# A change to a kernel

A Trainium2 kernel in raw Bass. Each change is traced through the code before it is run; then its result is given, and at the end why.

## The inputs

From the reference program:

~~~python
D_MODEL = 1024
BATCH = 1
SEQ = 512
DEPTH = 2
N_MIXERS = 4
D_FF = 2816
NORM_EPS = 1e-6
N_SUBLAYERS = 3
N_ADA = 3 * N_SUBLAYERS
POOL_WINDOWS = (2, 4, 8, 16)
POOL_GROUP = D_MODEL // len(POOL_WINDOWS)
POOL_MAX_W = max(POOL_WINDOWS)
FOX_HEADS = 16
FOX_HEAD_DIM = D_MODEL // FOX_HEADS
FOX_BLOCK = 128
S5_GROUP = 16
S5_GROUPS = D_MODEL // S5_GROUP
S5_STATE = 64
S5_DT_MIN = 1e-3
S5_DT_MAX = 1e-1
CONV_WIDTH = 3
LAYERS_PER_MIXER = tuple(len(range(m, DEPTH, N_MIXERS)) for m in range(N_MIXERS))
N_BRANCH = 4
BRANCH_WIDTH = 256
MLA_HEADS = 4
MLA_Q_LORA = 384
MLA_KV_LORA = 128
MLA_NOPE = 64
MLA_ROPE = 32
MLA_V = 64
FNET_GROUPS = 4
FNET_GROUP_DIM = 64
DIFF_HEADS = 4
DIFF_HEAD_DIM = 32
HGRN_HEADS = 4
HGRN_KEY_DIM = 64
HGRN_VAL_DIM = 64
HGRN_CHUNK = 64
D_FF_2 = -(-8 * D_MODEL // (3 * 256)) * 256
ROPE_THETA = 10000.0
Q_BLOCK = 128
EPS = 1e-6
IN_TOTAL = sum(IN_WIDTHS)
_drawn_inputs = setup_inputs
def setup_inputs(seed=0):
    out = dict(first_inputs(seed))
    for name, value in second_inputs(seed + 1).items():
        if name != "x":
            out[name + "_2"] = value
    return out
def setup_inputs(seed=0):
    import zlib
    import numpy as np
    out = dict(_drawn_inputs(seed))
    spreads = {}
    factors = {'norm_g': 3.896,
     'pool_scale': 3.194,
     'fox_q_gain': 8.0,
     'fox_k_gain': 8.0,
     'ln_mix_2': 3.004,
     'mla_g_qa_2': 8.0,
     'mla_g_kva_2': 8.0,
     'mla_g_qn_2': 8.0,
     'mla_g_kn_2': 8.0,
     'diff_g_qn_2': 8.0,
     'diff_g_kn_2': 8.0,
     'diff_g_sub_2': 33.15,
     'hgrn_g_on_2': 30.564,
     'ln_ffn_2': 4.047,
     'diff_lk2_2': 3.165}
    for name, (base, spread) in spreads.items():
        noise = np.random.default_rng([zlib.crc32(name.encode()), seed]).standard_normal(out[name].shape)
        drawn = base * np.exp(spread * noise) if base else spread * noise
        out[name] = jnp.asarray(drawn.astype(out[name].dtype))
    for name, factor in factors.items():
        out[name] = (out[name] * factor).astype(out[name].dtype)
    return out
~~~

## The kernel

This version passes the check below. Parts that the changes do not touch are left out, as marked.

~~~python
from contextlib import ExitStack
import numpy as np
import concourse.bass as bass
from concourse import mybir
F32 = mybir.dt.float32
F32R = mybir.dt.float32r
BF16 = mybir.dt.bfloat16
U8 = mybir.dt.uint8
ALU = mybir.AluOpType
ACT = mybir.ActivationFunctionType
AX = mybir.AxisListType
P = 128
S = 512
# ... lines 14 to 23 left out
ADA_COLS = 512
# ... lines 25 to 38 left out
VEC, NVEC = vec_columns()
# ... lines 40 to 48 left out
        self.vec = 0
        self.z = 0
        self.square = 0
        self.item = 0
# ... lines 53 to 55 left out
        self.qk = 0
        self.turn = 0
        self.split_o = 0
        self.part = 0
        self.rot = 0
# ... lines 61 to 65 left out
def build(nc, A, out):
    ctx = ExitStack()
    with ctx:
        def sem(name):
            return ctx.enter_context(nc.semaphore(name))
# ... lines 71 to 106 left out
        sg = at("sg", [P, 2 * S], F32, "pairs")
# ... lines 108 to 117 left out
        vec = small("vec", NVEC)
        consts = small("consts", NCONST)
        ident, ones, blk64, blk32, rot32, rot96, mask = (
# ... lines 121 to 125 left out
        sgain = small("sgain", 8)
# ... lines 127 to 140 left out
        bank = [ctx.enter_context(nc.psum_tensor(f"bank{i}", [P, S], F32)) for i in range(8)]
# ... lines 142 to 181 left out
        z_ready = sem("z_ready")
# ... lines 183 to 191 left out
        gnormed = sem("gnormed")
# ... lines 193 to 196 left out
        turned = sem("turned")
# ... lines 198 to 207 left out
        v_turned = sem("v_turned")
        v_ready = sem("v_ready")
        cum_ready = sem("cum_ready")
        part_done = sem("part_done")
        mix_loaded = [sem(f"mix_loaded{i}") for i in range(2)]
        rope_loaded = sem("rope_loaded")
# ... lines 214 to 219 stand in the diff
        split_ready = sem("split_ready")
        hinit_ready = sem("hinit_ready")
        hkeys_ready = sem("hkeys_ready")
        hfac_ready = sem("hfac_ready")
        hscored = sem("hscored")
        hcopied = sem("hcopied")
# ... lines 226 to 238 left out
        def chunk(t, i, n=1):
            if isinstance(i, int):
                return t[:, i * S:(i + n) * S]
            return t[:, bass.ds(i * S, n * S)]
# ... lines 243 to 264 left out
        def rbuf(i, rows):
            return chunk((sg, prod)[i % 4 // 2], i % 2)[0:rows]
        def wk(i, m=1):
            return work[:, i * S:(i + m) * S]
        def rk(i):
            return work_r[:, i * S:(i + 1) * S]
# ... lines 271 to 306 left out
        def fox_high(kind, c):
            return rk((FOX_QH if kind == "q" else FOX_KH) + c % 2)
        def fox_low(kind, c):
            return rk(FOX_AT[kind] + c % 2)
        fox_cum_parts = rk(FOX_CUM + 1)
# ... lines 312 to 316 left out
        def branch_out(e, c):
            first = 4 * ((e + 1) % 2)
            return chunk(o_parts, first + c), chunk(o_parts, first + 2 + c)
# ... lines 320 to 328 left out
        MLA_UQ, MLA_UKV, MLA_Q, MLA_K, MLA_V, MLA_P = 14, 17, 5, 9, 18, 20
        DIFF_V, DIFF_ROPE, DIFF_O, DIFF_P = 6, 8, 10, 12
        H_Q, H_I, H_F, H_G, H_V, H_K, H_B, H_T, H_SUM, H_OUT = 0, 2, 4, 8, 10, 12, 16, 20, 26, 12
        def ex(i, m=1):
            return extra[:, i * S:(i + m) * S]
        rope_m = (ex(4), ex(5))
        rope_d = (wk(DIFF_ROPE), wk(DIFF_ROPE + 1))
# ... lines 336 to 340 left out
            return range(0, 3), range(3, min(6, n_blocks)), range(min(6, n_blocks), n_blocks)
        def token_rows(first, t):
            return wk(first + t // 2)[:, (t % 2) * 256:(t % 2) * 256 + 256]
        def mla_norms(l):
            qa, kva = VEC["mla_g_qa"] + 3 * l, VEC["mla_g_kva"] + l
            return [dict(srcs=[wk(0), wk(1), wk(2)], ones=ones, rows=P, scale=1.0 / 384,
# ... lines 347 to 360 stand in the diff
            return dict(heads=heads, p=lambda h, a: wk(MLA_P + 4 * (h % 2), 4), pt=lambda kc: ex(kc),
                        split=lambda c: branch_out(1, c), plain=None)
        def diff_norms(l):
            kn = vec[:, VEC["diff_kn"] + l:VEC["diff_kn"] + l + 1]
            return [dict(srcs=[wk(c)], ones=blk32, rows=P, scale=1.0 / 32,
                         outs=[(wk(c), wk(c), sgain[:, 2:3] if c < 2 else kn)]) for c in range(4)]
        diff_hi = (rk(4), rk(5), extra_r[:, 4 * S:5 * S], extra_r[:, 5 * S:6 * S])
        diff_ropes = dict(chunks=[wk(c) for c in range(4)], splits=[(wk(c), diff_hi[c], rk(c)) for c in range(4)],
                         rot=rot32, cos=rope_d[0], sin=rope_d[1], rows=P)
        def diff_attention():
            def rows(m):
                return slice((m % 4) * 32, (m % 4) * 32 + 32)
            def parts_of(c, m):
                return diff_hi[c][rows(m)], rk(c)[rows(m)]
            heads = [dict(maps=[(parts_of(m // 4, m), parts_of(2 + m // 4, m)) for m in (2 * h, 2 * h + 1)],
                          v=[token_rows(DIFF_V, t)[:, h * 64:(h + 1) * 64] for t in range(TB)]) for h in range(4)]
            return dict(heads=heads, p=lambda h, a: wk(DIFF_P + 8 * (h % 2) + 4 * a, 4),
                        pt=lambda kc: ex(kc), split=None, plain=lambda c: wk(DIFF_O + c), neglam=neglam[:, 0:1])
        diff_sub_norms = [dict(srcs=[wk(DIFF_O + c)], ones=blk64, rows=P, scale=1.0 / 64,
                               outs=[(wk(DIFF_O + c), wk(DIFF_O + c), sgain[:, 3:4])]) for c in range(2)]
        def hgrn_norms(l):
            g = vec[:, VEC["hgrn_on"] + l:VEC["hgrn_on"] + l + 1]
            return [dict(srcs=[wk(H_OUT + c)], ones=blk64, rows=P, scale=1.0 / 64,
                         outs=[(wk(H_OUT + c), wk(H_OUT + c), g)]) for c in range(2)]
# ... lines 385 to 445 left out
        def _(sp):
            n = Tally()
            def load(src, rel, i=0, per=STAGES, shape=None):
# ... lines 449 to 455 left out
                sp.dma_start(dst, src.rearrange("(k p) c -> p k c", p=P)).then_inc(w_loaded[slot], 16)
            def ada_load(m, v, back=0):
# ... lines 458 to 465 left out
                src = rows[:, col:col + ADA_COLS] if isinstance(v, int) else rows[:, bass.ds(col, ADA_COLS)]
                sp.dma_start(ada_slot(m), src).then_inc(ada_loaded[m % ADA_SLOTS], 16)
            def ffn(i):
# ... lines 469 to 495 left out
                def step_out(j):
                    for c in range(12):
                        k0, k = DOWN_K[c % 3]
                        col = j * (4 * P) + (c // 3) * P
                        src = w_out[k0 * P:(k0 + k) * P]
# ... lines 501 to 509 left out
            def branch_load(l, f):
# ... lines 511 to 514 left out
                src = A["w_branch_2"][l, BRANCHES[f // DC]][:, d * P:(d + 1) * P]
                sp.dma_start(branch_slot(wb_raw, g).rearrange("p (k c) -> p k c", k=2),
                             src.rearrange("(k p) c -> p k c", p=P)).then_inc(wb_loaded[g % 2], 16)
            def load_tables(l):
                sp.wait_ge(x_written, DC * n.norm)
                for src, dst in [(A["dft_seq"][0], wk(FNET_SEQ, 4)), (A["dft_seq"][1], wk(FNET_SEQ + 4, 4)),
# ... lines 521 to 523 left out
                    sp.dma_start(dst, src.rearrange("(k p) c -> p k c", p=P)).then_inc(mix_loaded[l], 16)
                for i in range(2):
                    sp.dma_start(rope_m[i][0:96], A["rope_m"][i]).then_inc(mix_loaded[l], 16)
# ... lines 527 to 565 left out
        def _(pool):
            n = Tally()
            def add_squares():
                if n.norm == N_NORMS:
                    return
                for d in range(DC - 1):
                    e = (DC - 1) * n.norm + d
                    pool.wait_ge(sq_ready, n.xchunk + d + 1)
                    if d == 0:
                        if n.norm:
                            pool.wait_ge(stat_ready, n.norm)
                        nc.gpsimd.tensor_copy(ssum[:], chunk(sq, d % 2)).then_inc(ss_added, 1)
                    else:
                        pool.wait_ge(ss_added, e)
                        nc.gpsimd.tensor_tensor(ssum[:], ssum[:], chunk(sq, d % 2), ALU.add).then_inc(ss_added, 1)
# ... lines 581 to 593 left out
        def _(act):
            n = Tally()
            def convert(rel, i=0, per=STAGES):
# ... lines 597 to 606 left out
                nc.scalar.activation(weights(u, per * i)[0], stage[:, slot * WORDS:(slot + 1) * WORDS],
                                     ACT.Copy).then_inc(w_hi_ready, 1)
            def squares(d, i=0, per=0):
# ... lines 610 to 625 left out
                nc.scalar.activation(chunk(sq, d % 2), chunk(x, d + per * i), ACT.Square).then_inc(sq_ready, 1)
# ... lines 627 to 633 left out
            def shifted(high, k, shift):
# ... lines 635 to 643 left out
                nc.scalar.activation(high, chunk(sg, k % 2), ACT.Identity, bias=bias).then_inc(h_hi_ready, 1)
# ... lines 645 to 675 left out
            def split_high(ready, count, src, hi):
                act.wait_ge(ready, count)
                nc.scalar.activation(hi, src, ACT.Copy).then_inc(qk_hi_ready, 1)
# ... lines 679 to 707 left out
            def roots(items):
                table("natural_log_exp_and_others")
                for g in range(0, len(items), 4):
                    group = items[g:g + 4]
                    for k, it in enumerate(group):
                        n.square += len(it["srcs"])
                        act.wait_ge(gsum_done, n.square)
                        if n.item + k >= 4:
                            act.wait_ge(gnormed, n.item + k - 3)
# ... lines 717 to 719 left out
                    for k, it in enumerate(group):
                        r = rbuf(n.item + k, it["rows"])
                        act.wait_ge(gln_ready, n.item + k + 1)
                        nc.scalar.activation(r, r, ACT.Exp, scale=-0.5).then_inc(grstd_ready, 1)
                    n.item += len(group)
            def split_roped(r, first, last):
                for src, hi, _ in r["splits"][first:last]:
                    n.rot += 1
                    split_high(roped, n.rot, src, hi)
            def attention(at_, fills, tail=False):
                heads = at_["heads"]
                mp = len(heads[0]["maps"])
                def exps(h, blocks):
                    for k in blocks:
# ... lines 734 to 736 left out
                        if h >= 2 and k == 0:
                            act.wait_ge(turned, n.turn + 4 * (h - 1))
# ... lines 739 to 742 left out
                def copies(h, kcs):
                    for kc in kcs:
                        t = n.turn + 4 * h + kc
                        act.wait_ge(turned, t + 1)
                        if h >= 1:
                            act.wait_ge(head_done, n.head + h)
                        nc.scalar.activation(at_["pt"](kc)[:], TURNS[t % 2][:], ACT.Copy).then_inc(pt_ready[t % 2], 1)
                def output_high(h):
                    act.wait_ge(head_done, n.head + h + 1)
                    if at_["split"]:
                        dst, src = at_["split"](h // 2)[0], bank[3][:]
                    else:
                        dst, src = at_["plain"](h // 2)[:, 0:S // 2], bank[3][:, 0:S // 2]
                    nc.scalar.activation(dst, src, ACT.Copy).then_inc(o_hi_ready, 1)
# ... lines 757 to 785 left out
            def pool_mixer():
                act.dma_start(wk(POOL_BAND, 3)[:, 0:4 * (2 * P + 16)], A["pool_band"]).then_inc(band_loaded, 16)
                base = (n.norm - 1) * DC
                def turned(k):
                    act.wait_ge(h_turned, k + 1)
                    nc.scalar.activation(wk(POOL_T + k), bank[k % 2][:], ACT.Copy).then_inc(h_turned_copied, 1)
                def high(k):
                    act.wait_ge(pooled, k + 1)
                    nc.scalar.activation(chunk(h_hi, k), bank[2 + k % 2][:], ACT.Copy).then_inc(pooled_hi_ready, 1)
# ... lines 795 to 813 left out
            def fox():
                def evict(kind, c):
# ... lines 816 to 824 left out
                    nc.scalar.activation(dst[0:rows], fox_bank(kind, c)[0:rows, :], ACT.Copy).then_inc(z_ready, 1)
                    if rel:
                        convert(rel + 2)
                def inverse_root(kind, c):
                    item = 2 * c + (kind == "k")
                    act.wait_ge(gsum_done, item + 1)
                    if item >= 4:
                        act.wait_ge(gnormed, item - 3)
# ... lines 833 to 835 left out
                    act.wait_ge(gln_ready, item + 1)
                    nc.scalar.activation(r, r, ACT.Exp, scale=-0.5).then_inc(grstd_ready, 1)
                def high(kind, c):
                    act.wait_ge(gnormed, 2 * c + (kind == "k") + 1)
                    if c >= 2:
                        act.wait_ge(score_ready, 8 * (c - 1))
                    nc.scalar.activation(fox_high(kind, c), fox_raw(kind, c), ACT.Copy).then_inc(qk_hi_ready, 1)
                def turned_v(c):
                    act.wait_ge(v_turned, c + 1)
                    nc.scalar.activation(fox_raw("v", c), fox_bank("v", c)[:], ACT.Copy).then_inc(v_ready, 1)
# ... lines 846 to 855 left out
                def copies(c):
                    if c:
                        act.wait_ge(head_done, 2 * c)
                    for r in range(2):
                        act.wait_ge(fox_turned, 5 * c + r + 1)
                        nc.scalar.activation(fox_pt(0, r), fox_turns(0, r), ACT.Copy).then_inc(fox_pt_act, 1)
                    act.wait_ge(fox_turned, 5 * c + 5)
                    nc.scalar.activation(ex(2), bank[2][:], ACT.Copy).then_inc(fox_pt_act, 1)
                def split_out(c):
                    act.wait_ge(head_done, 2 * c + 2)
                    nc.scalar.activation(chunk(o_hi, c), bank[7][:], ACT.Copy).then_inc(o_hi_ready, 1)
# ... lines 867 to 912 left out
            def parts(dsts):
                for dst in dsts:
                    rows, cols = dst.shape
                    act.wait_ge(part_done, n.part + 1)
                    nc.scalar.activation(dst, bank[(n.z - n.zbase) % 4][0:rows, 0:cols], ACT.Copy) \
                        .then_inc(z_ready, 1)
                    n.part += 1
                    n.z += 1
            def splits(srcs, e):
                for c, src in enumerate(srcs):
                    nc.scalar.activation(branch_out(e, c)[0], src, ACT.Copy).then_inc(split_hi, 1)
                n.split += len(srcs)
            def recurrence(p):
                base = n.level // len(LEVELS)
                f = H_PASS[p]
                def keys(e):
# ... lines 929 to 934 left out
                    for half in range(2):
                        nc.scalar.activation(hv(h_turns(e), LEVELS[e])[:, :, half],
                                             hv(wk(H_K + 2 * half + p), LEVELS[e])[:, :, half], ACT.Copy)                             .then_inc(hkeys_ready, 1)
# ... lines 938 to 942 left out
                for e in range(MASKED, len(LEVELS)):
# ... lines 944 to 946 left out
                    for hp in range(2):
# ... lines 948 to 950 left out
                        if h < P:
                            own = h_own(p, hp)
                            got = bank[2 * (e % 3) + hp][:].rearrange("p (b c) -> p b c", b=TB)
                            for i in range(P // h):
                                rows, cols = slice(i * h, (i + 1) * h), slice((i ^ 1) * h, ((i ^ 1) + 1) * h)
                                nc.scalar.activation(own[rows, :, cols], got[rows, :, cols], ACT.Copy) \
                                    .then_inc(hcopied, 1)
                        else:
                            for c in range(TB):
                                run = c * P // h ^ 1
                                nc.scalar.activation(h_chunk(p, hp, c)[:, run * h:(run + 1) * h], h_bank(e, hp, c),
                                                     ACT.Copy).then_inc(hcopied, 1)
# ... lines 963 to 965 left out
                nc.scalar.activation(wk(H_OUT + p), bank[4][:], ACT.Copy).then_inc(hout_copied, 1)
            def mix(l):
# ... lines 968 to 975 left out
                parts([wk(FNET_A + t) for t in range(TB)])
                project("mla", 0, wk(0))
                parts([wk(FNET_O + c) for c in range(2)])
                act.wait_ge(z_ready, n.z)
                splits([wk(FNET_O + c) for c in range(2)], 0)
                for c in range(1, 4):
                    project("mla", c, wk(c))
                project("mla", 4, wk(4), 32)
# ... lines 984 to 998 stand in the diff
                    act.dma_start(rope_d[i], A["rope_d"][i]).then_inc(rope_loaded, 16)
                n.zbase = n.z
                for c in range(5):
                    project("diff", c, wk(c))
                roots(diff_norms(l)[0:2])
                project("diff", 5, wk(5))
                branch_high(DIFF_FILL)
                parts([token_rows(DIFF_V, t) for t in range(TB)])
                roots(diff_norms(l)[2:4])
                fill(DIFF_FILL)
                split_roped(diff_ropes, 0, 4)
# ... lines 1010 to 1015 left out
                act.wait_ge(gnormed, n.item)
                splits([wk(DIFF_O + c) for c in range(2)], 2)
# ... lines 1018 to 1023 left out
                parts([token_rows(H_V, t) for t in range(TB)])
# ... lines 1025 to 1030 left out
                splits([wk(H_OUT + c) for c in range(2)], 3)
                def merged_high(d):
                    act.wait_ge(merged_ready, (MERGES - DC) * (l + 1) - DC + d + 1)
                    nc.scalar.activation(chunk(m_hi, d), wk(MERGED + d), ACT.Copy, scale=0.5).then_inc(m_hi_ready, 1)
# ... lines 1035 to 1043 left out
            act.dma_start(vec[:], A["vec_table"]).then_inc(consts_loaded, 16)
            act.dma_start(consts[:], A["consts"]).then_inc(consts_loaded, 16)
            act.wait_ge(consts_loaded, 48)
            nc.scalar.activation(cond[:], vec[:, VEC["c"]:VEC["c"] + DC], ACT.Silu).then_inc(silu_c, 1)
            act.wait_ge(lb_steps, 1)
            nc.scalar.activation(lbw[:, 4:12], lbw[:, 4:12], ACT.Exp).then_inc(lb_steps, 1)
            for d in range(DC):
                act.wait_ge(x_in_t, d + 1)
                if d == DC - 1:
                    (first, rest), (t_first, t_rest) = halves(x, d), halves(bank[d % 4], 0)
                    nc.scalar.activation(first, t_first, ACT.Copy).then_inc(x_half, 1)
                    nc.scalar.activation(rest, t_rest, ACT.Copy).then_inc(x_written, 1)
                else:
                    nc.scalar.activation(chunk(x, d), bank[d % 4][:], ACT.Copy).then_inc(x_written, 1)
# ... lines 1058 to 1080 left out
        def _(dve):
            n = Tally()
            chain = [0]
            def link(ins):
                chain[0] += 1
                ins.then_inc(dve_chain, 1)
                dve.wait_ge(dve_chain, chain[0])
            def convert(rel, i=0, per=STAGES):
# ... lines 1089 to 1092 left out
                hi, lo = weights(u, per * i)
# ... lines 1094 to 1096 left out
            def ada_add(m, v=0):
# ... lines 1098 to 1102 left out
                if k == 0:
                    if not (isinstance(v, int) and n.vec == ADA_FIRST and v == 0):
                        dve.wait_ge(mod_summed, n.vec - ADA_FIRST + 1 + v)
# ... lines 1106 to 1110 left out
            def ada_finish(v=0):
                dve.wait_ge(mod_summed, n.vec - ADA_FIRST + v + 2)
# ... lines 1113 to 1116 left out
                nc.vector.tensor_tensor(dst, MODS[:, 0:DC], b, ALU.add).then_inc(mod_ready, 1)
            def norm(s):
# ... lines 1119 to 1129 left out
                def low(k):
# ... lines 1131 to 1137 left out
                    if k == 0:
                        for half, (lo, t, hi) in enumerate(zip(halves(h_lo, 0), halves(sg, 0), halves(h_hi, 0))):
                            dve.wait_ge((h_hi_half, h_hi_ready)[half], (n.norm, e)[half] + 1)
                            ins = nc.vector.scalar_tensor_tensor(lo, t, shift[:, 0:1], hi.bitcast(F32), ALU.add,
# ... lines 1142 to 1176 left out
            def residual(d, y, i=0, per=0):
# ... lines 1178 to 1183 left out
                nc.vector.scalar_tensor_tensor(chunk(x, d + per * i), y, cd, chunk(x, d + per * i),
                                               ALU.mult, ALU.add).then_inc(x_written, 1)
# ... lines 1186 to 1245 left out
            def split_low(src, hi, lo):
                dve.wait_ge(qk_hi_ready, n.qk + 1)
                nc.vector.tensor_tensor(lo, src, hi.bitcast(F32), ALU.subtract).then_inc(qk_ready, 1)
                n.qk += 1
# ... lines 1250 to 1256 left out
            def fill(f):
# ... lines 1258 to 1263 left out
                if f >= DC:
# ... lines 1265 to 1269 left out
                    nc.vector.tensor_tensor(m, m, gs[:], ALU.add).then_inc(merged_ready, 1)
# ... lines 1271 to 1276 left out
            def normalise(items):
                for it in items:
                    r = rbuf(n.item, it["rows"])
                    dve.wait_ge(grstd_ready, n.item + 1)
                    for dst, src, gn in it["outs"]:
                        ins = nc.vector.scalar_tensor_tensor(dst[0:it["rows"]], src[0:it["rows"]],
                                                             gn[0:it["rows"]], r, ALU.mult, ALU.mult)
                    ins.then_inc(gnormed, 1)
                    n.item += 1
            def attention(at_, fills, tail=False):
# ... lines 1287 to 1312 left out
                def output_low(h):
                    dve.wait_ge(o_hi_ready, n.opair + h // 2 + 1)
                    if at_["split"]:
                        hi, lo_ = at_["split"](h // 2)
                        ins = nc.vector.tensor_tensor(lo_, bank[3][:], hi.bitcast(F32), ALU.subtract)
# ... lines 1318 to 1335 left out
            def pool_mixer(s):
# ... lines 1337 to 1342 left out
                link(nc.vector.tensor_tensor(coef[:], coef[:], vec[:, VEC["pool_scale"]:VEC["pool_scale"] + DC],
# ... lines 1344 to 1354 left out
                n.unit += 4
            def splits(srcs, e):
                for c, src in enumerate(srcs):
                    dve.wait_ge(split_hi, n.split + c + 1)
                    hi, lo = branch_out(e, c)
                    nc.vector.tensor_tensor(lo, src, hi.bitcast(F32), ALU.subtract).then_inc(split_ready, 1)
                n.split += len(srcs)
            def ropes(r, first, last):
                for i in range(first, last):
                    xc, t = r["chunks"][i], chunk(sg, i % 2)[0:r["rows"]]
                    dve.wait_ge(rot_done, n.rot + 1)
                    link(nc.vector.tensor_tensor(t, bank[n.rot % 4][0:r["rows"], :], r["sin"], ALU.mult))
                    link(nc.vector.tensor_tensor(xc, xc, r["cos"], ALU.mult))
                    nc.vector.tensor_tensor(xc, xc, t, ALU.add).then_inc(roped, 1)
                    n.rot += 1
                    if i > first:
                        split_low(*r["splits"][i - 1])
                split_low(*r["splits"][last - 1])
            def layer_products(l):
                a = VEC["lam"] + 4 * l
                link(nc.vector.tensor_tensor(neglam[:, 0:1], vec[:, a:a + 1], vec[:, a + 1:a + 2], ALU.mult))
                nc.vector.tensor_tensor(neglam[:, 1:2], vec[:, a + 2:a + 3], vec[:, a + 3:a + 4], ALU.mult) \
                    .then_inc(lam_steps, 1)
            def layer_scalars(l):
                init = 0.8 - 0.6 * float(np.exp(-0.3 * l))
                for col, name, f in ((1, "mla_qn", 96.0 ** -0.5), (2, "diff_qn", 32.0 ** -0.5),
# ... lines 1381 to 1386 stand in the diff
                if l == 0:
                    link(nc.vector.memset(lb[:, 0:4], 0.0))
                    link(nc.vector.memset(lb[:, 4:8], 1.0))
                else:
                    link(nc.vector.tensor_tensor(lb[:, 0:4], lbw[:, 12:16], lbw[:, 4:8], ALU.mult))
                    link(nc.vector.tensor_scalar(lb[:, 4:8], lb[:, 0:4], -1.0, 1.0, ALU.mult, ALU.add))
            def gates(l):
                for c in range(4):
                    f = wk(H_F + c)
                    link(nc.vector.tensor_scalar(f, f, lb[:, 4 + c:5 + c], lb[:, c:c + 1], ALU.mult, ALU.add))
                link(nc.vector.tensor_scalar(wk(H_K, 4), wk(H_F, 4), -1.0, 1.0, ALU.mult, ALU.add))
            def totals(first, last):
                for h in LEVELS[first:last]:
                    runs = h_all_totals(h // 2).rearrange("p (n t) -> p n t", t=2)
                    link(nc.vector.tensor_tensor(h_all_totals(h), runs[:, :, 0], runs[:, :, 1], ALU.mult))
# ... lines 1402 to 1406 left out
            def recurrence(p):
                base = n.level // len(LEVELS)
                f = H_PASS[p]
                def longer(e):
# ... lines 1411 to 1415 left out
                    for chunk_, half, back in ((H_K, 0, 0), (H_K + 2, 1, 1), (H_B, 0, 1), (H_B + 2, 1, 0)):
                        if chunk_ == H_B:
                            dve.wait_ge(hscored, 2 * (n.level + e))
                        part = hv(wk(chunk_ + p), g)[:, :, half]
                        total = h_totals(2 * back + p, g).rearrange("p (n t) -> p n t", t=2)
                        other = total[:, :, 1 - half:2 - half].to_broadcast([P, S // (2 * g), g])
                        nc.vector.tensor_tensor(part, part, other, ALU.mult).then_inc(hfac_ready, 1)
# ... lines 1423 to 1442 left out
            def mix(l, s):
# ... lines 1444 to 1449 left out
                splits([wk(FNET_O + c) for c in range(2)], 0)
# ... lines 1451 to 1453 left out
                dve.wait_ge(z_ready, n.z + 2)
# ... lines 1455 to 1457 left out
                dve.wait_ge(z_ready, n.z + 3)
                square(latents, 2)
                square(compressed, 0)
                next_weights("mla", 4)
                n.z += 4
                dve.wait_ge(z_ready, n.z)
# ... lines 1464 to 1487 stand in the diff
                for c in range(4):
                    next_weights("diff", c)
                norms = diff_norms(l)
                dve.wait_ge(z_ready, n.z + 4)
                squares(norms[0:2])
                next_weights("diff", 4)
# ... lines 1494 to 1497 left out
                normalise(norms)
                dve.wait_ge(gnormed, n.item)
                dve.wait_ge(rope_loaded, 32 * (l + 1))
                ropes(diff_ropes, 0, 4)
# ... lines 1502 to 1507 left out
                normalise(diff_sub_norms)
                next_weights("hgrn", H_ORDER[0])
                splits([wk(DIFF_O + c) for c in range(2)], 2)
# ... lines 1511 to 1513 left out
                dve.wait_ge(z_ready, n.z)
                gates(l)
                next_weights("hgrn", H_ORDER[4])
                nc.vector.tensor_tensor(wk(H_SUM, 2), wk(H_K, 2), wk(H_K + 2, 2), ALU.add).then_inc(hinit_ready, 1)
# ... lines 1518 to 1523 left out
                dve.wait_ge(z_ready, n.z + 4)
# ... lines 1525 to 1535 left out
                dve.wait_ge(gnormed, n.item)
                dve.wait_ge(z_ready, n.z)
# ... lines 1538 to 1553 left out
            def fox(s):
                def low_weights(kind, c):
                    convert(fox_unit[kind, c] + 2)
                def squared(kind, c):
                    q = 2 * c + (kind == "k")
                    dve.wait_ge(z_ready, fox_unit[kind, c] + 1)
                    if q >= 2:
                        dve.wait_ge(gsum_done, q - 1)
                    src = fox_raw(kind, c)
                    nc.vector.tensor_tensor(chunk(sq, q % 2), src, src, ALU.mult).then_inc(gsq_ready, 1)
                def normed(kind, c):
                    item = 2 * c + (kind == "k")
                    dve.wait_ge(grstd_ready, item + 1)
                    gn = sgain[:, 0:1] if kind == "q" else vec[:, VEC["fox_k"]:VEC["fox_k"] + 1]
                    nc.vector.scalar_tensor_tensor(fox_raw(kind, c), fox_raw(kind, c), gn, rbuf(item, P), ALU.mult,
                                                   ALU.mult).then_inc(gnormed, 1)
                def low(src, hi, lo):
                    dve.wait_ge(qk_hi_ready, n.qk + 1)
                    nc.vector.tensor_tensor(lo, src, hi.bitcast(F32), ALU.subtract).then_inc(qk_ready, 1)
# ... lines 1573 to 1582 left out
                def normalise(c):
                    dve.wait_ge(exp_ready, 8 * c + 8)
                    link(nc.vector.reciprocal(rinv[:, 0:8], rsum[:, 0:8]))
                    for (b, r), _, _ in FOX_READS:
                        p = wk(FOX_P + 4 * r, 4)[:, b * S:b * S + (b + 1) * P]
                        col = r * 4 + b
                        nc.vector.tensor_scalar(p, p, rinv[:, col:col + 1], None, ALU.mult).then_inc(p_scaled, 1)
# ... lines 1590 to 1602 left out
                dve.wait_ge(z_ready, 1)
# ... lines 1604 to 1613 left out
                nc.vector.tensor_tensor_scan(cum, prod[0:16, S:2 * S], f, 0.0, ALU.mult, ALU.add).then_inc(cum_ready, 1)
# ... lines 1615 to 1678 left out
            for k in range(DC):
# ... lines 1680 to 1682 left out
                else:
                    dve.wait_ge(ada_first_added, k)
                    ins = nc.vector.scalar_tensor_tensor(ada_first_acc[:], ada_first[:, k], cond[:, k:k + 1],
# ... lines 1686 to 1711 left out
        def _(pe):
# ... lines 1713 to 1738 left out
            def ada_sum(v=0):
                pe.wait_ge(ada_added, (n.vec - ADA_FIRST + v + 1) * ADA_PER_VEC)
                pe.wait_ge(mod_ready, n.vec + v)
# ... lines 1742 to 1798 left out
            def free_bank():
                at_ = n.z - n.zbase
                if n.z:
                    pe.wait_ge(z_ready, n.z - 3 if at_ >= 4 else n.zbase)
# ... lines 1803 to 1813 left out
            def branch(l, f):
# ... lines 1815 to 1824 left out
                for c in range(2):
                    hi, lo = branch_out(f // DC, c)
# ... lines 1827 to 1838 left out
            def stat(it, a):
                rows, q = it["rows"], n.square
                pe.wait_ge(gsq_ready, q + 1)
                if a == 0 and n.item >= 2:
                    pe.wait_ge(gln_ready, n.item - 1)
# ... lines 1844 to 1848 left out
            def attention(at_, l, fills, tail=False):
# ... lines 1850 to 1866 left out
                def turn(h, kc):
# ... lines 1868 to 1873 left out
                    ins.then_inc(turned, 1)
# ... lines 1875 to 1970 left out
            def part(emit):
                emit(free_bank()).then_inc(part_done, 1)
                n.part += 1
            def ropes(r, first, last):
                for xc in r["chunks"][first:last]:
                    if n.rot >= 4:
                        pe.wait_ge(roped, n.rot - 3)
                    nc.tensor.matmul(bank[n.rot % 4][0:r["rows"], :], r["rot"], xc, start=True, stop=True) \
                        .then_inc(rot_done, 1)
                    n.rot += 1
                    n.qk += 1
# ... lines 1982 to 2028 left out
            def mix(l):
# ... lines 2030 to 2033 left out
                pe.wait_ge(z_ready, n.z)
                pe.wait_ge(mix_loaded[l], 16 * 6)
                for t in range(TB):
# ... lines 2037 to 2041 left out
                    part(emit)
                turned_in = n.z
                project("mla", 0)
                pe.wait_ge(z_ready, turned_in)
                for c in range(2):
                    def emit(b):
                        for m in range(2 * TB):
                            sin, t = m // TB, m % TB
                            ins = nc.tensor.matmul(b[:], wk(FNET_A + t)[:, c * 256 + sin * P:c * 256 + sin * P + P],
                                                   wk(FNET_SEQ + 4 * sin + t), start=m == 0, stop=m == 2 * TB - 1)
                        return ins
                    part(emit)
                for c in range(1, 4):
                    project("mla", c)
                latents, compressed = mla_norms(l)
                stat(latents, 0)
                stat(latents, 1)
                project("mla", 4, 32)
# ... lines 2060 to 2065 stand in the diff
                        for k in range(3):
                            ins = nc.tensor.matmul(b[0:96, :], w_uq[:, k, h * 96:(h + 1) * 96], wk(k), start=k == 0,
                                                   stop=k == 2)
                        return ins
                    part(emit)
                for h in range(4):
                    part(lambda b: nc.tensor.matmul(b[0:64, :], w_ukv[:, h * P:h * P + 64], wk(3), start=True,
# ... lines 2073 to 2078 left out
                for t in range(TB):
                    part(lambda b: nc.tensor.matmul(b[:, 0:256], wk(3)[:, t * P:(t + 1) * P], w_v, start=True,
                                                    stop=True))
                stats(heads[4:6])
                gate(MLA_FILL + 1, 2, 4)
                stats(heads[6:8])
                gate(MLA_FILL + 1, 4, DC)
                pe.wait_ge(z_ready, n.z)
                pe.wait_ge(gnormed, n.item - 4)
# ... lines 2088 to 2095 stand in the diff
                pe.wait_ge(qk_ready, n.qk)
                attention(mla_attention(), l, MLA_FILL + 4)
                n.zbase = n.z
                for c in range(5):
                    project("diff", c)
                norms = diff_norms(l)
                stats(norms[0:2])
                project("diff", 5)
                pe.wait_ge(z_ready, n.z)
# ... lines 2105 to 2107 left out
                pe.wait_ge(z_ready, n.z)
                pe.wait_ge(gnormed, n.item)
                ropes(diff_ropes, 0, 4)
# ... lines 2111 to 2113 left out
                pe.wait_ge(roped, n.rot)
                pe.wait_ge(qk_ready, n.qk)
# ... lines 2116 to 2122 left out
                pe.wait_ge(z_ready, n.z)
# ... lines 2124 to 2126 left out
                pe.wait_ge(z_ready, n.z)
# ... lines 2128 to 2138 left out
            def fox():
                def unit(kind, c, k0=0, k1=DC):
                    if k0 == 0:
                        if kind == "k":
                            pe.wait_ge(v_ready, c) if c else pe.wait_ge(z_ready, 1)
# ... lines 2144 to 2149 left out
                def stat(kind, c):
                    item = 2 * c + (kind == "k")
                    pe.wait_ge(gsq_ready, item + 1)
                    nc.tensor.matmul(fox_bank(kind, c)[:], blk64, chunk(sq, item % 2), start=True, stop=True) \
                        .then_inc(gsum_done, 1)
                def turn_v(c):
                    pe.wait_ge(z_ready, fox_unit["v", c] + 1)
# ... lines 2157 to 2318 left out
BRANCHES = (1, 0, 2, 3)
# ... lines 2320 to 2333 left out
        OWN_UNITS.add(sum(UNITS_OF[s_[0]] for s_ in STAGE_ORDER[:at_]) + 1)
# ... lines 2335 to 2358 left out
def constants():
# ... lines 2360 to 2368 left out
    rot = -1.0 * ((i[:, None] == i[None] + 16) & first[None]) + ((i[:, None] == i[None] - 16) & ~first[None])
    put("rot32", rot)
    rot96 = rot.copy()
# ... lines 2372 to 2387 left out
    cos, sin = np.tile(np.cos(ang), (2, 1)), np.tile(np.sin(ang), (2, 1))
    rope_m = np.stack([np.concatenate([np.ones((64, S)), cos]), np.concatenate([np.zeros((64, S)), sin])])
    rope_d = np.stack([np.tile(cos, (4, 1)), np.tile(sin, (4, 1))])
# ... lines 2391 to 2396 left out
def kernel(**inputs):
# ... lines 2398 to 2404 left out
    A = {name: nc.dram_tensor(f"in_{name}", a.shape, mybir.dt.from_np(a.dtype), kind="ExternalInput").ap()
# ... lines 2406 to 2410 left out
~~~

## The check

Each version is built for the chip and then run in the instruction-level simulator with its race detector on. The run must end, and the outputs must be finite and agree with the reference within bounds. A version can fail by a data race, a semaphore race, a deadlock, NaN or inf, wrong values, a read of memory that it has not written, or a refusal by the build. The simulator fills memory that was never written with NaN and refuses most reads of bytes that still belong to an earlier tile.

## Change 1, to the kernel above

~~~diff
--- before.py
+++ after.py
@@ -214,6 +214,9 @@
         lam_steps = sem("lam_steps")
         lb_steps = sem("lb_steps")
         kr_placed = sem("kr_placed")
+        kr_gained = sem("kr_gained")
+        kr_roped = sem("kr_roped")
+        kr_copied = sem("kr_copied")
         rot_done = sem("rot_done")
         roped = sem("roped")
         split_hi = sem("split_hi")
@@ -347,14 +350,14 @@
                          outs=[(wk(c), wk(c), vec[:, qa + c:qa + c + 1]) for c in range(3)]),
                     dict(srcs=[wk(3)], ones=ones, rows=P, scale=1.0 / P, outs=[(wk(3), wk(3), vec[:, kva:kva + 1])])]
         def mla_head_norms(l):
-            kn = vec[:, VEC["mla_kn"] + l:VEC["mla_kn"] + l + 1]
             return [dict(srcs=[wk(c)], ones=ones, rows=96, scale=1.0 / 96,
-                         outs=[(wk(c), wk(c), sgain[:, 1:2] if c < MLA_K else kn)])
+                         outs=[(wk(c), wk(c), sgain[:, 1:2] if c < MLA_K else sgain[:, 4:5])])
                     for c in list(range(MLA_Q, MLA_Q + 4)) + list(range(MLA_K, MLA_K + 4))]
-        mla_ropes = dict(chunks=[wk(c)[0:96] for c in list(range(MLA_Q, MLA_Q + 4)) + list(range(MLA_K, MLA_K + 4))],
-                         splits=[(wk(c)[0:96], rk(c - MLA_Q if c < MLA_K else 13 + c - MLA_K)[0:96], rk(c)[0:96])
-                                 for c in list(range(MLA_Q, MLA_Q + 4)) + list(range(MLA_K, MLA_K + 4))],
+        kr, kr_turned = wk(4)[64:96], chunk(sg, 0)
+        mla_ropes = dict(chunks=[wk(MLA_Q + h)[0:96] for h in range(4)],
+                         splits=[(wk(MLA_Q + h)[0:96], rk(h)[0:96], rk(MLA_Q + h)[0:96]) for h in range(4)],
                          rot=rot96[0:96, 0:96], cos=rope_m[0][0:96], sin=rope_m[1][0:96], rows=96)
+        mla_keys = [(wk(MLA_K + h)[0:96], rk(13 + h)[0:96], rk(MLA_K + h)[0:96]) for h in range(4)]
         def mla_attention():
             heads = [dict(maps=[((rk(h)[0:96], rk(MLA_Q + h)[0:96]), (rk(13 + h)[0:96], rk(MLA_K + h)[0:96]))],
                           v=[token_rows(MLA_V, t)[:, h * 64:(h + 1) * 64] for t in range(TB)]) for h in range(4)]
@@ -984,15 +987,21 @@
                 branch_high(MLA_FILL)
                 roots(mla_norms(l))
                 fill(MLA_FILL)
+                parts([kr_turned[0:96]])
                 parts([wk(MLA_Q + h)[0:96] for h in range(4)])
                 parts([wk(MLA_K + h)[0:64] for h in range(4)])
                 roots(mla_head_norms(l)[0:4])
                 parts([token_rows(MLA_V, t) for t in range(TB)])
                 roots(mla_head_norms(l)[4:8])
+                act.wait_ge(kr_roped, l + 1)
+                for h in range(4):
+                    ins = nc.scalar.activation(wk(MLA_K + h)[64:96], kr, ACT.Copy)
+                ins.then_inc(kr_copied, 1)
                 fill(MLA_FILL + 1)
                 split_roped(mla_ropes, 0, 4)
+                for h, (src, hi, _) in enumerate(mla_keys):
+                    split_high(gnormed, n.item - 3 + h, src, hi)
                 fill(MLA_FILL + 2)
-                split_roped(mla_ropes, 4, 8)
                 fill(MLA_FILL + 3)
                 attention(mla_attention(), MLA_FILL + 4)
                 for i in range(2):
@@ -1381,6 +1390,9 @@
                                      (3, "diff_sub", 1.0 - init)):
                     link(nc.vector.tensor_scalar(sgain[:, col:col + 1], vec[:, VEC[name] + l:VEC[name] + l + 1], f,
                                                  None, ALU.mult))
+                kn = VEC["mla_kn"] + l
+                nc.vector.tensor_scalar(sgain[0:64, 4:5], vec[0:64, kn:kn + 1], 1.0, None, ALU.mult)
+                link(nc.vector.memset(sgain[64:96, 4:5], 1.0))
                 dve.wait_ge(lam_steps, 3 * l + 3)
                 link(nc.vector.tensor_tensor(neglam[:, 0:1], neglam[:, 3:4], neglam[:, 2:3], ALU.subtract))
                 link(nc.vector.tensor_scalar(neglam[:, 0:1], neglam[:, 0:1], -init, None, ALU.add))
@@ -1464,24 +1476,36 @@
                 for h in range(4):
                     ins = nc.vector.tensor_copy(wk(MLA_K + h)[64:96], wk(4)[0:32])
                 ins.then_inc(kr_placed, 1)
+                dve.wait_ge(kr_placed, l + 1)
+                kn = VEC["mla_kn"] + l
+                nc.vector.tensor_scalar(kr, wk(MLA_K)[64:96], vec[64:96, kn:kn + 1], None, ALU.mult) \
+                    .then_inc(kr_gained, 1)
                 branch_low(MLA_FILL)
                 normalise([latents, compressed])
                 fill(MLA_FILL)
+                dve.wait_ge(z_ready, n.z + 1)
+                dve.wait_ge(mix_loaded[l], 16 * 6)
+                t = kr_turned[64:96]
+                link(nc.vector.tensor_tensor(t, t, mla_ropes["sin"][64:96], ALU.mult))
+                link(nc.vector.tensor_tensor(kr, kr, mla_ropes["cos"][64:96], ALU.mult))
+                nc.vector.tensor_tensor(kr, kr, t, ALU.add).then_inc(kr_roped, 1)
+                n.z += 1
                 heads = mla_head_norms(l)
                 dve.wait_ge(z_ready, n.z + 4)
                 squares(heads[0:4])
                 dve.wait_ge(z_ready, n.z + 8)
-                dve.wait_ge(kr_placed, l + 1)
                 squares(heads[4:6])
                 normalise(heads[0:4])
                 squares(heads[6:8])
-                normalise(heads[4:8])
                 n.z += 12
                 dve.wait_ge(gnormed, n.item)
-                dve.wait_ge(mix_loaded[l], 16 * 6)
-                ropes(mla_ropes, 0, 4)
+                ropes(mla_ropes, 0, 2)
+                dve.wait_ge(kr_copied, l + 1)
+                normalise(heads[4:8])
                 fill(MLA_FILL + 1)
-                ropes(mla_ropes, 4, 8)
+                ropes(mla_ropes, 2, 4)
+                for key in mla_keys:
+                    split_low(*key)
                 fill(MLA_FILL + 2)
                 fill(MLA_FILL + 3)
                 attention(mla_attention(), MLA_FILL + 4)
@@ -2060,6 +2084,8 @@
                 stat(latents, 2)
                 stat(compressed, 0)
                 fill(l, MLA_FILL)
+                pe.wait_ge(kr_gained, l + 1)
+                part(lambda b: nc.tensor.matmul(b[0:96, :], rot96[64:96, 0:96], kr, start=True, stop=True))
                 pe.wait_ge(gnormed, n.item)
                 for h in range(4):
                     def emit(b):
@@ -2088,8 +2114,7 @@
                 ropes(mla_ropes, 0, 4)
                 branch(l, MLA_FILL + 1)
                 gate(MLA_FILL + 2)
-                pe.wait_ge(gnormed, n.item)
-                ropes(mla_ropes, 4, 8)
+                n.qk += 4
                 branch(l, MLA_FILL + 2)
                 fill(l, MLA_FILL + 3)
                 pe.wait_ge(roped, n.rot)
~~~

### Trace

1. Diff, hunk by hunk.
 - New semaphores `kr_gained`, `kr_roped`, `kr_copied`.
 - `mla_head_norms` takes its key gain from `sgain[:, 4:5]`. `kr` is `wk(4)[64:96]`, `kr_turned` is `chunk(sg, 0)`, `mla_ropes` shrinks to the four queries, and `mla_keys` lists the key splits.
 - ScalarE: copies a PSUM part into `kr_turned[0:96]`, copies `kr` into four key tiles, and splits keys on `gnormed`.
 - VectorE `layer_scalars`: fills `sgain` column 4, rows 0 to 95.
 - VectorE `mix`: gains and ropes `kr` once, then orders `ropes(0, 2)`, `normalise(heads[4:8])`, `ropes(2, 4)`, key splits.
 - TensorE: one part with `rot96[64:96, 0:96]`, placed before the `gnormed` wait.
 - TensorE: the second rope group and its `gnormed` wait go, and `n.qk += 4` replaces them.

2. Arithmetic. The key RMS uses the raw 96 rows. The rope rows now get the gain first, then the rotation, then the per-token root. A per-token factor commutes with the rotation, so the product is unchanged. Rows 0 to 63 had cos 1 and sin 0, so skipping their rope loses nothing. `sgain` rows 0:64 hold the gain and rows 64:96 hold 1.0. The memset is linked before the next instruction, and columns 0 to 3 are the other users printed.

3. New operands. `rot96[64:96, 0:96]` and `kr` both start at partition 64 with K=32. The output is `b[0:96]`, 512 fp32, one bank. `parts` reads shape (96, 512) and copies it to SBUF. `kr` is written by `nc.vector.tensor_scalar(kr, wk(MLA_K)[64:96], ...)` after `dve.wait_ge(kr_placed, l + 1)`, and TensorE waits on `kr_gained`. Nothing is read unwritten here. These operands are legal.

4. Are raw key rows overwritten before they are squared? ScalarE copies `kr` into `wk(MLA_K + h)[64:96]` only after `roots(mla_head_norms(l)[4:8])`, which waits `act.wait_ge(gsum_done, n.square)` for every key head. Each `gsum_done` follows `gsq_ready`, hence VectorE's square. The same ScalarE code waits `kr_roped`. Closed.

5. Counts. The extra part adds one to `n.part` and `n.z` on ScalarE, one through `part` on TensorE, and `n.z += 1` on VectorE, so `z_ready` waits at `n.z + 4` and `n.z + 8` shift consistently. `qk`: four query splits plus four key splits, eight as before. TensorE counts four in `ropes` and four by `n.qk += 4`. Key splits wait `gnormed` at `n.item - 3 + h`, the four key items in order.

6. Can the new order hang? VectorE's `ropes(0, 2)` needs `rot_done` and two high splits; ScalarE reaches `split_roped` after the roots, the copy and `fill(MLA_FILL + 1)`. The roots for key items wait `gnormed, n.item + k - 3`, at most the last query item, already normalised. VectorE's `kr_copied` wait is met by ScalarE before its splits. No cycle shows in the printed lines; the body of ScalarE `fill` is left out.

7. `kr_turned` is `sg` chunk 0. Who else holds it? `rbuf(i)` is `chunk((sg, prod)[i % 4 // 2], i % 2)`: residue 0 is sg 0, 1 is sg 1, 2 is prod 0, 3 is prod 1. Fox uses items 0 to 15 from zero, so if `n.item` carries on at 16 in `mix(0)`, latents are item 16, sg 0. VectorE increments `kr_gained` before `normalise([latents, compressed])`, and TensorE issues the part before `pe.wait_ge(gnormed, n.item)`. ScalarE may therefore overwrite sg 0 while VectorE still reads the latents' root. Only the unprinted interior of `fill` could order it. The starting item is also unprinted, so this stays probable.

8. Does the moved `normalise(heads[4:8])` still find its roots? The four key items are consecutive, so they cover all four residues whatever the starting item: two of them live in sg 0 and sg 1. With a base of 16 they are items 22 to 25: prod 0, prod 1, sg 0, sg 1.
 VectorE now runs `ropes(mla_ropes, 0, 2)` first. Trip i=0 writes `t = chunk(sg, 0)[0:96]`, trip i=1 writes `chunk(sg, 1)[0:96]`. ScalarE writes the same chunks in `roots(...[4:8])`: the root's log step, then `nc.scalar.activation(r, r, ACT.Exp, scale=-0.5)`.

9. What could order these? ScalarE waits `gsum_done` and `gnormed` of items at most 21; VectorE signalled those before its ropes. VectorE's ropes wait `rot_done`; TensorE's rope follows `pe.wait_ge(z_ready, n.z)`, whose copies precede the key roots, and `gnormed, n.item - 4`, the query items. The low split of rope 0 waits ScalarE's later high split, but that comes after `t` of ropes 0 and 1 has been written. `kr_copied` is awaited only after `ropes(0, 2)`. So rope 0's write of sg 0 has no edge to ScalarE's writes there. The old order put `normalise(heads[4:8])` and `dve.wait_ge(gnormed, n.item)` ahead of every rope, closing this.

10. Consequence: if the roots land first, the rope scratch destroys them before the key normalise; if the rope is in progress, the roots spoil its scratch. For a base of 34 in `mix(1)`, key items are 40 to 43, with 40 and 41 in sg, so the clash recurs. The Trainium skill's overview page states that engines run in parallel and synchronise only through semaphores, so unsynchronised access to one memory is a hazard.

11. Weighing: arithmetic, operands and counts hold. The clash on `sg` between VectorE's rope scratch and ScalarE's key roots is unordered for any item base, and the `kr_turned` write may race earlier. Wrong values would follow, but the race detector should report the unordered access first. The forecast is a data race.

Verdict before the run: it fails with a data race (chance of passing: 4 in 100).

### Result

The version failed with a data race.

~~~text
RaceCondition: Single-core race (core 0)
WRITE(sg_64) without proper synchronization with prior op READ(sg_64) which is DVE instruction #1227, but this WRITE is only synchronized with DVE instructions through #1224.
Prior Instruction I-8121 : DVE TensorScalarPtr out=[dt.float32@work_54_set+1024:[[22528, 128], [1, 512]]] in=[dt.float32@work_54_set+1024:[[22528, 128], [1, 512]], dt.float32@vec_69_set+242:[[279, 128], [1, 1]], dt.float32@sg_64_set:[[1024, 128], [1, 512]]] op0=AluOpType.mult reverse0=False op1=AluOpType.mult reverse1=False apply_transpose=False is_tensor_scalar_addr=False is_scalar_tensor_tensor=True is_tensor_tensor_scan=False negate_second_output=False  update:S[gnormed]++1
Current Instruction I-3836 : ACT Activation wait:S[part_done]>=7 out=[dt.float32@sg_64_set:[[1024, 96], [1, 512]]] in=[dt.float32@bank1_set:[[512, 96], [1, 512]], 0, 1, 0] func=ActivationFunctionType.Copy  update:S[z_ready]++1
~~~

## Trying a fix

Step 7 found it: DVE #1227 is the latents' third `normalise` output, `wk(2)`, with its root in `sg` chunk 0; the ACT copy waits only `part_done` 7. It needs `gnormed`. Steps 8 and 9's rope clash needs the key `normalise` before `ropes(mla_ropes, 0, 2)`.

~~~diff
--- before.py
+++ after.py
@@ -988,4 +988,5 @@
                 roots(mla_norms(l))
                 fill(MLA_FILL)
+                act.wait_ge(gnormed, n.item)
                 parts([kr_turned[0:96]])
                 parts([wk(MLA_Q + h)[0:96] for h in range(4)])
@@ -1498,9 +1499,9 @@
                 normalise(heads[0:4])
                 squares(heads[6:8])
+                dve.wait_ge(kr_copied, l + 1)
+                normalise(heads[4:8])
                 n.z += 12
                 dve.wait_ge(gnormed, n.item)
                 ropes(mla_ropes, 0, 2)
-                dve.wait_ge(kr_copied, l + 1)
-                normalise(heads[4:8])
                 fill(MLA_FILL + 1)
                 ropes(mla_ropes, 2, 4)
~~~

ScalarE now fills `kr_turned` only after both latent items are normalised, and the ropes take `sg` only after VectorE has read every key root. No new cycle shows: VectorE reaches the latents' `normalise` before its fill, and ScalarE signals `kr_copied` without needing a rope. Counts stay as they were. The left-out bodies of `fill` and `free_bank`, and earlier users of `wk(4)`, remain the main risk; a pass is likely. Chance of passing: 82 in 100.

The patched version passed the check.

The pass confirms that the two hunks together suffice; the patched version was not run on a chip. The new wait cures the reported race, and waiting for the compressed item too is slightly more than `sg` needs: `n.item - 1` should do in `mix(0)` (not run). Neither hunk was tested alone. The second gives up running the first two query ropes before the key normalise. "Without needing a rope" is false: `kr_copied` follows `act.wait_ge(kr_roped, l + 1)`, though it needs no query rope.

## Why change 1 failed

A write into a reused buffer has to wait for the last read of what it held. `roots` did so by `act.wait_ge(gnormed, n.item + k - 3)`; the added copy brought no such wait.

A chip would be exposed too: the Trainium skill's overview says the engines run in parallel and unsynchronised access to one memory is a real hazard. An early copy would spoil the normalised latents (not run).

The trace in hindsight. The forecast was right. Step 7 named the reported pair but held it "probable", because the starting item and the inside of `fill` are unprinted. The message settles both: the root is at `sg` offset 0, as for item 16, and nothing before the copy orders it past that read. Steps 8 to 10 gave most weight to the rope scratch against the key roots. No run reported that clash, so it rests on the printed order alone; the patched version removes it by normalising the keys first. Step 7 carries the result and holds. Step 9's conclusion stands, but its sentence on `gsum_done` is wrong: TensorE raises that semaphore, not VectorE, and `roots` waits for it on the key items too, as step 4 says. The squares behind it still precede the ropes. Steps 5 and 8 lean on left-out lines: the `n.z` update in `free_bank` and the roots' log step.

To carry over. When a change gives a new tensor a slot in a rotating scratch buffer, work out which items hold that slot at that moment and find the wait that puts their last read before the new write, above all when the new producer is released by an earlier semaphore than those readers raise.
